# A change to a kernel

A Trainium2 kernel in raw Bass for eight cores. Each change is traced through the code before it is run; then its result is given, and at the end why.

## The inputs

From the reference program:

~~~python
D_MODEL = 1024
BATCH = 4
SEQ = 4096
DEPTH = 1
N_Q_HEADS = 16
N_KV_HEADS = 4
HEAD_DIM = 64
Q_WIDTH = N_Q_HEADS * HEAD_DIM
KV_WIDTH = N_KV_HEADS * HEAD_DIM
WINDOW = 128
BLOCK = 128
GMLP_WIDTH = 1024
GMLP_GROUPS = 8
GMLP_GROUP_DIM = GMLP_WIDTH // GMLP_GROUPS
CHUNK = 128
D_FF = 4 * D_MODEL
LN_EPS = 1e-5
DEEPNORM_ALPHA = (2 * DEPTH) ** 0.25
DEEPNORM_BETA = (8 * DEPTH) ** -0.25
IN_SPLITS = (Q_WIDTH, KV_WIDTH, KV_WIDTH, 2 * GMLP_WIDTH, D_MODEL, D_MODEL)
IN_WIDTH = sum(IN_SPLITS)
kernel_name = "hybrid_swa_gmlp_gated_deepnorm"
def setup_inputs(seed: int = 0) -> dict:
    key = jax.random.key(seed)
    ks = jax.random.split(key, 18)
    f32 = jnp.float32
    L = DEPTH
    def nrm(k, shape, s):
        return jax.random.normal(k, shape, f32) * s
    return {
        "x": jax.random.normal(ks[0], (BATCH, SEQ, D_MODEL), f32),
        "w_in": nrm(ks[1], (L, D_MODEL, IN_WIDTH), D_MODEL ** -0.5),
        "b_in": nrm(ks[2], (L, IN_WIDTH), 0.02),
        "attn_sinks": nrm(ks[3], (L, N_Q_HEADS), 0.5),
        "gmlp_ln_g": 1.0 + nrm(ks[4], (L, GMLP_WIDTH), 0.05),
        "gmlp_ln_b": nrm(ks[5], (L, GMLP_WIDTH), 0.02),
        "gmlp_w_s": nrm(ks[6], (L, GMLP_GROUPS, CHUNK, CHUNK), CHUNK ** -0.5),
        "gmlp_b_s": 1.0 + nrm(ks[7], (L, GMLP_GROUPS, CHUNK), 0.1),
        "w_branch_attn": nrm(ks[8], (L, Q_WIDTH, D_MODEL), Q_WIDTH ** -0.5),
        "w_branch_gmlp": nrm(ks[9], (L, GMLP_WIDTH, D_MODEL), GMLP_WIDTH ** -0.5),
        "w_out": nrm(ks[10], (L, D_MODEL, D_MODEL), DEEPNORM_BETA * D_MODEL ** -0.5),
        "ln1_g": 1.0 + nrm(ks[11], (L, D_MODEL), 0.05),
        "ln1_b": nrm(ks[12], (L, D_MODEL), 0.02),
        "w_up": nrm(ks[13], (L, D_MODEL, D_FF), D_MODEL ** -0.5),
        "w_down": nrm(ks[14], (L, D_FF, D_MODEL), DEEPNORM_BETA * D_FF ** -0.5),
        "ln2_g": 1.0 + nrm(ks[15], (L, D_MODEL), 0.05),
        "ln2_b": nrm(ks[16], (L, D_MODEL), 0.02),
    }
~~~

## The kernel

This version passes the check below. Parts that the changes do not touch are left out, as marked.

~~~python
import contextlib
import numpy as np
import concourse.bass as bass
import concourse.mybir as mybir
from concourse.bass_utils import run_bass_kernel_spmd
F32 = mybir.dt.float32
BF16 = mybir.dt.bfloat16
AF = mybir.ActivationFunctionType
ALU = mybir.AluOpType
AX = mybir.AxisListType
D = 1024
SEQ = 4096
# ... lines 13 to 27 left out
    def wait_ge(self, sem, value):
        if self.met.get(id(sem), 0) < value:
            self.raw.wait_ge(sem, value)
            self.met[id(sem)] = value
def build_program():
# ... lines 33 to 52 left out
    with contextlib.ExitStack() as st:
# ... lines 54 to 103 left out
        x1T = reg2
# ... lines 105 to 110 left out
        X1, X2 = (xflat[1][:, 2048 * i:2048 * i + 2048].rearrange("p (k n) -> p k n", k=4) for i in range(2))
        X4 = regK[:, 0:2048].rearrange("p (k n) -> p k n", k=4)
        lnb = lnf[:, 0:1536].bitcast(BF16)
        U2, U3, U4 = ([(lnb, xflat[0])[sl][:, 1024 * i:1024 * i + 1024].rearrange("p (k n) -> p k n", k=4) for sl in range(2)] for i in range(3))
# ... lines 115 to 131 left out
        UP, DN = (17, 19, 25, 29), (21, 23, 27, 31)
# ... lines 133 to 146 left out
        wide = (2, 3)
# ... lines 148 to 156 left out
        for q in seven:
# ... lines 158 to 160 left out
            if q in wide:
# ... lines 162 to 180 left out
        def h_done(engine, g, q, fi, th):
            if q in wide:
                P = 2 * (fi // 4) + fi % 2
# ... lines 184 to 195 left out
        w_no, n_w = numbers(products)
        u_no, n_u = numbers([u[1:] for u in mlp if u[0] == "u"])
        k_no, n_k1 = numbers([(q, P) for q in wide for P in range(4)])
# ... lines 199 to 205 left out
        S_ahead = {(g, q): g * sum(8 if v in wide else 11 for v in seven) + sum(8 if v in wide else 11 for v in seven if v < q)
# ... lines 207 to 217 left out
        (p_bias, p_zv, p_zu, p_cb, p_sp, p_k, p_v, p_q, p_g, p_b, p_S, p_T, p_V, p_A, p_o, p_x, p_up, p_dn, p_w, p_u) = sems(
            "p_bias p_zv p_zu p_cb p_sp p_k p_v p_q p_g p_b p_S p_T p_V p_A p_o p_x p_up p_dn p_w p_u")
        (a_wz, a_z, a_zu, a_k, a_vs, a_q, a_g, a_e, a_bs, a_PT, a_AT, a_xb, a_xT, a_sq, a_s2, a_t, a_h, a_sd, a_r2, a_me, a_u1, a_u2, a_u3, a_ur, a_hw) = sems(
            "a_wz a_z a_zu a_k a_vs a_q a_g a_e a_bs a_PT a_AT a_xb a_xT a_sq a_s2 a_t a_h a_sd a_r2 a_me a_u1 a_u2 a_u3 a_ur a_hw")
        (v_warm, v_ones1, v_zero, v_xc, v_wz, v_bz, v_mh, v_vx, v_hg, v_ws, v_id, v_on, v_Cg, v_ng, v_n4, v_zt, v_zs, v_za, v_ze, v_vl, v_s1, v_sg,
         v_V, v_mx, v_nm, v_dn, v_rc, v_ab, v_mb, v_m1, v_mT, v_r1, v_os, v_oa, v_oe, v_af, v_x1, v_h, v_r2, v_me, v_ye, v_y1, v_y,
         v_fs, v_fa, v_S, v_W, v_ad, v_xw, v_X, v_U, v_yu, v_hw) = sems(
            "v_warm v_ones1 v_zero v_xc v_wz v_bz v_mh v_vx v_hg v_ws v_id v_on v_Cg v_ng v_n4 v_zt v_zs v_za v_ze v_vl v_s1 v_sg "
            "v_V v_mx v_nm v_dn v_rc v_ab v_mb v_m1 v_mT v_r1 v_os v_oa v_oe v_af v_x1 v_h v_r2 v_me v_ye v_y1 v_y "
            "v_fs v_fa v_S v_W v_ad v_xw v_X v_U v_yu v_hw")
# ... lines 228 to 235 left out
        def loaded(g, n):
            i = g * NW + n
            return d_ring[i % NSLOT], 16 * (i // NSLOT + (i % NSLOT > 1))
        block = st.enter_context(nc.Block())
        @block.tensor
        def _(raw):
# ... lines 242 to 255 left out
            def weights(g, n):
                if slot(g, n) > 1:
                    pe.wait_ge(*loaded(g, n))
# ... lines 259 to 382 left out
            def dense_unit(g, u, b):
                if u[0] == "q":
                    query(g, u[1], u[2], b)
                elif u[0][0] == "g":
# ... lines 387 to 435 left out
                pe.wait_ge(v_ab, 32 * g + 4 * j + 4)
                take(4, a_AT, 8 * g + j + 1)
                AT = ps[:, 4, :].bitcast(BF16)
                for i in range(8):
                    ins = raw.transpose(out=AT[:, i * 128:(i + 1) * 128], in_=ablk[:, j % 2, i // 2, i % 2 * 128:(i % 2 + 1) * 128],
                                        identity=identb[:])
                ins.then_inc(p_A, 1)
            def out_proj(g, blk):
                th, c0 = blk // 4, blk % 4 * 128
                b2 = next_bank(2)
                pe.wait_ge(v_mT, 16 * g + 8 * th + 8)
                for half in range(2):
                    weights(g, O + half)
                    take(b2 + half, v_r1, 8 * g + blk + 1)
                    ins = mm8(ps[:, b2 + half, :], lambda k: mixT[:, th, k, c0:c0 + 128], lambda k: w8(slot(g, O + half))[:, k, :])
                ins.then_inc(p_o, 1)
                where["o", g, blk] = b2
            def x1_turned(g, blk):
                pe.wait_ge(a_xb, 8 * g + blk + 1)
                b = take(next_bank(), a_xT, 8 * g + blk + 1)
                XT = ps[:, b, :].bitcast(BF16)
                xb = scr[:, 6 + blk % 3, :].bitcast(BF16)
                for e in range(8):
                    ins = raw.transpose(out=XT[:, e * 128:(e + 1) * 128], in_=xb[:, e * 128:(e + 1) * 128], identity=identb[:])
                ins.then_inc(p_x, 1)
                where["x", g, blk] = b
            def up(g, q, fi, th):
                i = up_no[q, fi, th]
                n = UP[q] + fi // 4
                weights(g, n)
                pe.wait_ge(a_xT, 8 * g + 4 * th + 4)
                b = take(next_bank(), *((a_sq, n_up * g + i + 1) if (q, fi, th) in alone else (v_h, n_hv * g + hv_no[q, fi, th])))
                c0 = fi % 4 * 128
                mm8(ps[:, b, :], lambda k: w8(slot(g, n))[:, k, c0:c0 + 128], lambda k: x1T[:, th, k, :]).then_inc(p_up, 1)
                where["up", g, i] = b
            def down(g, q, blk, fis=range(8)):
                th, c0 = blk // 4, blk % 4 * 128
                onto = is_seeded(g, blk)
                if fis[0] == 0:
                    b2 = where["dn", g, q, blk] = next_bank(2)
                    for half in range(2):
                        if onto:
                            where["free", g, blk, half] = held[b2 + half]
                            held[b2 + half] = (a_r2, sd_no[g, blk])
                        else:
                            take(b2 + half, v_r2, r2_no[g, blk])
                    if onto:
                        pe.wait_ge(a_sd, sd_no[g, blk])
                b2 = where["dn", g, q, blk]
                for fi in fis:
                    weights(g, DN[q] + fi // 4)
                    h_done(pe, g, q, fi, th)
                    wd = ring[slot(g, DN[q] + fi // 4) % NSLOT][:, :].rearrange("p (f n) -> p f n", f=4)
                    for half in range(2):
                        ins = raw.matmul(ps[:, b2 + half, :], lhsT=hid(q, th)[:, fi, c0:c0 + 128],
                                         rhs=wd[:, fi % 4, half * 512:(half + 1) * 512], start=(fi == 0 and not onto), stop=(fi == 7),
                                         skip_group_check=True)
                if fis[-1] == 7:
                    ins.then_inc(p_dn, 1)
            def pair_product(g, q, P, m):
                sl, pi = P // 2, P % 2
                n = UP[q] + sl
                w = w8(slot(g, n))
                a, c = slice(pi * 128, pi * 128 + 128), slice(256 + pi * 128, 384 + pi * 128)
                nu = 4 * (2 * len(wide) * g + 2 * wide.index(q) + sl + 1)
                k = n_k1 * g + k_no[q, P]
                if m == 1:
                    weights(g, n)
                    b = where["u", g, q, P, 1] = take(next_bank(), a_hw, n_hw * g + hw_no[q, P, False])
                    b6 = where["u", g, q, P, 6] = next_bank()
                    where["ufree", g, q, P] = held[b6]
                    held[b6] = (a_hw, n_hw * g + hw_no[q, P, True])
                    lhs, rhs = w[:, 0:4, a], x1T[:, 0, 0:4]
                elif m == 2:
                    pe.wait_ge(a_u1, k)
                    b = where["u", g, q, P, 1]
# ... lines 512 to 519 stand in the diff
                    pe.wait_ge(a_u2, k)
                    b = where["u", g, q, P, 6]
# ... lines 522 to 535 stand in the diff
                for i in range(4):
                    ins = raw.matmul(ps[:, b, :], lhsT=lhs[:, i], rhs=rhs[:, i, :], start=(m in (1, 7) and i == 0), stop=(i == 3),
                                     skip_group_check=True)
                ins.then_inc(p_u, 1)
            def down_last(g, blk):
                th, c0 = blk // 4, blk % 4 * 128
                b2 = next_bank(2)
                for ip, (n0, n) in enumerate(LAST):
                    b = (b2 + ip) % 8
                    where["free", ip] = held[b]
                    where["dn_last", ip] = b
                    pe.wait_ge(a_sd, sd_no[g, blk] + ip)
                    for fi in range(8):
                        wd = ring[slot(g, DN[3] + fi // 4) % NSLOT][:, :].rearrange("p (f n) -> p f n", f=4)
                        ins = raw.matmul(ps[:, b, 0:n], lhsT=hid(3, th)[:, fi, c0:c0 + 128],
                                         rhs=wd[:, fi % 4, n0:n0 + n], start=False, stop=(fi == 7), skip_group_check=True)
                    ins.then_inc(p_dn, 1)
            def seventh(g, q, m, j):
                wd = [ring[slot(g, DN[q] + i) % NSLOT][:, :].rearrange("p (f n) -> p f n", f=4) for i in range(2)]
                h0, h1 = hid(q, 0), hid(q, 1)
                ns, nt = S_ahead[g, q], 8 * (len(seven) * g + seven.index(q))
                n_S = 8 if q in wide else 11
                b = where.get(("w", g, q, {2: 1, 5: 6, 3: 6, 4: 7}.get(m, m), j))
                if m == 1:
                    weights(g, DN[q])
                    h_done(pe, g, q, 3, 0)
                    b = take(next_bank(), v_xw, n_xw * g + xw_no[q, 2, j])
                    lhs, rhs = h0[:, 0:4], wd[0][:, :, 0:512]
                elif m == 7:
                    pe.wait_ge(v_S, ns + 2)
                    pe.wait_ge(v_W, nt + 4)
                    b = take(next_bank(), v_xw, n_xw * g + xw_no[q, 4, j])
                    lhs, rhs = S3, wd[0][:, :, 512:1024]
                elif m == 2:
                    weights(g, DN[q] + 1)
                    h_done(pe, g, q, 7, 0)
                    pe.wait_ge(a_t, n_t * g + t_no[q, 1, j])
                    lhs, rhs = h0[:, 4:8], wd[1][:, :, 0:512]
                elif m == 6:
                    pe.wait_ge(v_S, ns + n_S - 1)
                    pe.wait_ge(v_W, nt + 6)
                    b = take(next_bank(), v_xw, n_xw * g + xw_no[q, 3, j])
                    lhs, rhs = S2, T2
                elif m == 5:
                    pe.wait_ge(a_t, n_t * g + t_no[q, 6, j])
                    lhs, rhs = h1[:, 0:4], T1
                elif m == 3:
                    pe.wait_ge(v_S, ns + n_S)
                    pe.wait_ge(a_t, n_t * g + t_no[q, 5, j])
                    lhs, rhs = S4, wd[1][:, :, 512:1024]
                else:
                    h_done(pe, g, q, 7, 1)
                    pe.wait_ge(v_W, nt + 8)
                    pe.wait_ge(v_xw, n_xw * g + xw_no[q, 7, j])
                    lhs, rhs = h1[:, 4:8], T4
                for k in range(4):
                    ins = raw.matmul(ps[:, b, :], lhsT=lhs[:, k, j * 128:(j + 1) * 128], rhs=rhs[:, k, :],
                                     start=(m in (1, 6, 7) and k == 0), stop=(k == 3), skip_group_check=True)
                ins.then_inc(p_w, 1)
                where["w", g, q, m, j] = b
            turn_k = [0]
            n_k, n_v = 0, 0
            for g in range(NG):
                turn_k[0] = 0
                if g == 0:
                    zv_first()
                else:
                    for blk in range(NB):
                        zv_block(g, blk)
                if g == 0:
                    for i in range(13):
                        zu(g, i // 2, i % 2)
                    spatial_bias()
                    zu(g, 6, 1)
                    zu(g, 7, 0)
                    spatial(g, 0)
                    zu(g, 7, 1)
# ... lines 613 to 672 left out
                for u in mlp:
                    if u[0] == "up":
                        up(g, *u[1:])
                    elif u[0] == "w":
                        seventh(g, *u[1:])
                    elif u[0] == "u":
                        pair_product(g, *u[1:])
                    elif u[0] == "part":
                        down(g, u[1], u[2], range(4))
                    elif u[2] < 3:
                        down(g, u[1], u[2], range(4, 8))
                    elif g == NG - 1 and u[1:] == (3, NB - 1):
# ... lines 685 to 688 left out
        def _(raw):
# ... lines 690 to 706 left out
            def key(g, c, part, i):
# ... lines 708 to 711 left out
                for half in range(2):
                    hk = 2 * c + half
                    pr = slice(half * 64, half * 64 + 64)
                    po = slice(64 - half * 64, 128 - half * 64)
# ... lines 716 to 742 left out
            def dense_unit(g, u):
                if u[0] == "q":
                    query(g, u[1], u[2])
                elif u[0][0] == "g":
# ... lines 747 to 775 left out
            def x1_turned(g, blk):
                act.wait_ge(p_x, 8 * g + blk + 1)
                c0 = blk % 4 * 128
                func(x1T[:, blk // 4, :, c0:c0 + 128], ps[:, where["x", g, blk], :].bitcast(BF16).rearrange("p (e t) -> p e t", e=8),
# ... lines 780 to 822 left out
            def pair_kept(g, q, P, m):
                if m in (7, 4):
                    return
                act.wait_ge(p_u, n_u * g + u_no[q, P, m])
# ... lines 827 to 830 left out
                elif m in (6, 5):
                    if P >= 2:
                        act.wait_ge(v_yu, n_hw * g + yu_no[q, P - 2, m == 5])
                    elif P == 1:
                        act.wait_ge(v_ad, n_ad * g + ad_no[q - 1, 6, 3])
                    elif q == wide[0]:
# ... lines 837 to 845 left out
            def kept(g, q, m, j):
                if m == 6:
                    act.wait_ge(v_ad, n_ad * g + ad_no[q, 6, j])
                else:
                    act.wait_ge(p_w, n_w * g + w_no[q, m, j])
# ... lines 851 to 855 left out
                elif q != seven[0]:
# ... lines 857 to 859 left out
                if q in wide and m == 1 and j in (1, 2):
                    act.wait_ge(v_yu, n_hw * g + yu_no[q, 3, j == 2])
                elif last and m == 1:
                    act.wait_ge(v_ad, n_ad * g + ad_no[last[0], 6, last[1]])
                elif last:
# ... lines 865 to 871 left out
            for g in range(NG):
# ... lines 873 to 945 left out
                for u in mlp:
                    if u[0] == "up":
                        up(g, *u[1:])
                    elif u[0] == "w":
                        if u[2] in (1, 5, 6):
                            kept(g, *u[1:])
                    elif u[0] == "u":
                        pair_kept(g, *u[1:])
                    elif u[0] == "down" and (g, u[2]) != (NG - 1, NB - 1):
# ... lines 955 to 962 left out
        def _(raw):
            dve = Once(raw)
            def tt(out, in0, in1, op):
                return raw.tensor_tensor(out=out, in0=in0, in1=in1, op=op)
            def stt(out, in0, scalar, in1, op0, op1):
                return raw.scalar_tensor_tensor(out=out, in0=in0, scalar=scalar, in1=in1, op0=op0, op1=op1)
            def z_sum(th, half, second, n):
                hs = slice(half * 512, half * 512 + 512)
                for b4 in range(4):
# ... lines 972 to 977 left out
                    tt(zt[:, hs], ps[:, 4 * half + b4, :], zt[:, hs] if second else bzv[:, hs], ALU.add).then_inc(v_zt, 1)
            def z_block(g, blk):
# ... lines 980 to 984 left out
                tt(h2(6 + 2 * (blk % 3)), pair(where["zv", g, blk]), bzv, ALU.add).then_inc(v_zt, 1)
            def z_of(g, blk):
                return zf[blk // 4][:, blk % 4, :] if g == 0 else h2(6 + 2 * (blk % 3))
            def z_stats(g, blk):
# ... lines 989 to 998 left out
                raw.tensor_scalar(out=t[:, 14:15], in0=t[:, 13:14], scalar1=EPS, scalar2=None, op0=ALU.add).then_inc(v_ze, 1)
            def z_norm(g, blk):
# ... lines 1001 to 1005 left out
                raw.tensor_scalar(out=vln[:, blk, :], in0=z_of(g, blk), scalar1=t[:, 12:13], scalar2=t[:, 15:16],
                                  op0=ALU.subtract, op1=ALU.mult).then_inc(v_vl, 1)
            def spatial(g, gi):
                for th in range(2):
# ... lines 1010 to 1014 left out
                    stt(scr[:, i % 3, :].rearrange("p (a t) -> p a t", a=4), ps[:, 6 + th, :].rearrange("p (a t) -> p a t", a=4),
                        bcol[:, 32 + gi:33 + gi], Cg[:, gi, :].unsqueeze(1).broadcast_to([128, 4, 128]), ALU.mult, ALU.add).then_inc(v_s1, 1)
                for th in range(2):
# ... lines 1018 to 1020 left out
                    tt(sgT[:, th, gi, :], scr[:, i % 3, :], uT[:, gi, th * 512:(th + 1) * 512], ALU.mult).then_inc(v_sg, 1)
            def value(g, b0, i):
# ... lines 1023 to 1025 left out
                tt(Vaug[:, b0:b0 + n, :, 0:64], ps[:, where["v", g, b0], 0:n * 256].rearrange("p (b h d) -> p b h d", b=n, h=4),
                   brow.rearrange("p (h d) -> p h d", h=4).unsqueeze(1).broadcast_to([128, n, 4, 64]), ALU.add).then_inc(v_V, 1)
            def maxima(g, t):
                th, hk, bb = units[t]
                j = t // 4
                first = g == 0 and t % 4 == 0 and th == 0
# ... lines 1032 to 1040 left out
                mk = masks[:, 1 if first else 0, :].rearrange("p (s n) -> p s n", s=2)
                mv = h2(2 * (t % 2)).rearrange("p (s r) -> p s r", s=2)[:, :, 0:384].rearrange("p s (a n) -> p s a n", a=2)
                b = 2 * (t % 2)
                for sub in range(2):
                    raw.tensor_tensor_reduce(
                        out=mv[:, sub], in0=ps[:, b:b + 2, sub * 192:(sub + 1) * 192], in1=mk[:, sub].unsqueeze(1).broadcast_to([128, 2, 192]),
                        scale=1.0, scalar=-3.0e38, op0=ALU.add, op1=ALU.max, accum_out=mx[:, 2 * bb + sub:2 * bb + sub + 1]).then_inc(v_mx, 1)
# ... lines 1048 to 1050 left out
            def normed(g, t):
# ... lines 1052 to 1057 left out
                tt(d[:, 0:4], Ov[:, :, 64:65].rearrange("p j o -> p (j o)"), bes[:, j % 3, 16 + bb * 4:20 + bb * 4], ALU.add).then_inc(v_dn, 1)
# ... lines 1059 to 1063 left out
                tt(ablk[:, j % 2, bb, :].rearrange("p (j d) -> p j d", j=4), Ov[:, :, 0:64], d[:, 4:8].unsqueeze(2).broadcast_to([128, 4, 64]),
                   ALU.mult).then_inc(v_ab, 1)
            def branch(g, kind, e, th):
                m = gate_no(kind, e, th)
                dve.wait_ge(p_b, 32 * g + m + 1)
                dve.wait_ge(a_g, 32 * g + m + 1)
                tg, y = scr[:, 9 + m % 3, :], ps[:, where[kind, g, e, th], :]
                if kind == "b_gb":
                    stt(mixb[:, th, e, :], tg, 1.0, y, ALU.add, ALU.mult).then_inc(v_mb, 1)
                    return
                stt(tg, tg, 1.0, y, ALU.add, ALU.mult).then_inc(v_m1, 1)
                dve.wait_ge(v_m1, 16 * g + m - 15)
                dve.wait_ge(v_mb, 16 * g + e * 2 + th + 1)
                tt(mixT[:, th, e, :], tg, mixb[:, th, e, :], ALU.add).then_inc(v_mT, 1)
            def dense_unit(g, u):
                if u[0][0] == "b":
                    branch(g, u[0], u[1], u[2])
            def out_rows(g, blk):
                n = 8 * g + blk
                t, r1 = lst[:, blk % 4, :], h2(2 * (blk % 3))
                dve.wait_ge(p_o, n + 1)
                dve.wait_ge(d_xr[blk % 3], 16 * (3 * g + blk // 3 + 1) - (16 * g if blk % 3 == 2 else 0))
                if blk >= 3:
                    dve.wait_ge(v_x1, n - 2)
                stt(r1, xres[blk % 3], 2.0 * ALPHA, pair(where["o", g, blk]), ALU.mult, ALU.add).then_inc(v_r1, 1)
                dve.wait_ge(v_r1, n + 1)
                for h in range(2):
                    raw.bn_stats(out=t[:, h * 6:h * 6 + 6], in_=r1[:, h * 512:(h + 1) * 512]).then_inc(v_os, 1)
                dve.wait_ge(v_os, 2 * n + 2)
                raw.bn_aggr(out=t[:, 12:14], in_=t[:, 0:12]).then_inc(v_oa, 1)
                dve.wait_ge(v_oa, n + 1)
                raw.tensor_scalar(out=t[:, 14:15], in0=t[:, 13:14], scalar1=4.0 * EPS, scalar2=None, op0=ALU.add).then_inc(v_oe, 1)
            def out_affine1(g, blk):
                t, r1 = lst[:, blk % 4, :], h2(2 * (blk % 3))
                dve.wait_ge(d_ln, 16 * (2 * g + 1))
                stt(r1, r1, t[:, 12:13], lnbuf[:, 0, :], ALU.subtract, ALU.mult).then_inc(v_af, 1)
            def out_affine2(g, blk):
                n = 8 * g + blk
                dve.wait_ge(v_af, n + 1)
                dve.wait_ge(g_or, n + 1)
                stt(x1[:, blk, :], h2(2 * (blk % 3)), lst[:, blk % 4, 15:16], lnbuf[:, 1, :], ALU.mult, ALU.add).then_inc(v_x1, 1)
            def up(g, q, fi, th):
                i = up_no[q, fi, th]
                if (q, fi, th) in alone:
                    if q in seven and th == 1:
                        sums_of_h(g, q, fi)
                        sums_of_w(g, q, fi)
                    return
                dve.wait_ge(a_sq, n_up * g + i + 1)
                stt(hid(q, th)[:, fi, :], ps[:, where["up", g, i], :], 0.0, scr[:, 9 + i % 3, :], ALU.is_gt, ALU.mult).then_inc(v_h, 1)
                if q in seven and th == 1:
                    sums_of_h(g, q, fi)
                    sums_of_w(g, q, fi)
            def sums_of_h(g, q, fi):
                h0, h1 = hid(q, 0), hid(q, 1)
                ns = S_ahead[g, q]
                h_done(dve, g, q, fi, 1)
                if fi in (1, 3):
                    ks = slice(fi - 1, fi + 1)
                    tt(S3[:, ks, :], h0[:, ks, :], h1[:, ks, :], ALU.subtract).then_inc(v_S, 1)
                if fi in (5, 6, 7):
                    ks, n = (slice(0, 2), 0) if fi == 5 else (slice(fi - 4, fi - 3), fi - 5)
                    dve.wait_ge(v_S, ns + 2)
                    tt(h1[:, ks, :], h1[:, ks, :], h1[:, 4 + ks.start:4 + ks.stop, :], ALU.add).then_inc(v_S, 1)
                    dve.wait_ge(v_S, ns + 3 + 3 * n)
                    tt(S2[:, ks, :], h1[:, ks, :], h0[:, ks, :], ALU.subtract).then_inc(v_S, 1)
                    dve.wait_ge(v_S, ns + 4 + 3 * n)
                    tt(S4[:, ks, :], h0[:, 4 + ks.start:4 + ks.stop, :], S2[:, ks, :], ALU.subtract).then_inc(v_S, 1)
            def sums_of_pairs(g, q, P):
                h0, h1 = hid(q, 0), hid(q, 1)
                ns = S_ahead[g, q]
                for th in range(2):
                    h_done(dve, g, q, tiles(P)[0], th)
                if P == 1:
                    for ks in (slice(0, 2), slice(2, 4)):
                        tt(S3[:, ks, :], h0[:, ks, :], h1[:, ks, :], ALU.subtract).then_inc(v_S, 1)
                if P >= 2:
                    ks, k4 = slice(P - 2, P + 1, 2), slice(P + 2, P + 5, 2)
                    n = ns + 2 + 3 * (P - 2)
                    dve.wait_ge(v_S, n)
                    tt(h1[:, ks, :], h1[:, ks, :], h1[:, k4, :], ALU.add).then_inc(v_S, 1)
                    dve.wait_ge(v_S, n + 1)
# ... lines 1146 to 1179 stand in the diff
                if m == 5:
                    dve.wait_ge(a_u3, n_k1 * g + k_no[q, P])
                else:
                    dve.wait_ge(p_u, n_u * g + u_no[q, P, 4])
                    dve.wait_ge(a_u2, n_k1 * g + k_no[q, P])
                dve.wait_ge(v_hw, n - 1)
                if (q, P, m) == (wide[0], 0, 5):
                    h_done(dve, g, *ups[-1])
                y = scr[:, 9, :]
                tt(y, ps[:, where["u", g, q, P, 7], :], pair_buf(P, 5 if th else 6), ALU.add).then_inc(v_yu, 1)
                dve.wait_ge(v_yu, n)
                stt(hid(q, th)[:, tiles(P)[1], :], y, 0.0, y, ALU.max, ALU.mult).then_inc(v_hw, 1)
            def sums_of_w(g, q, fi):
                nt = 8 * (len(seven) * g + seven.index(q))
                b1, b2 = (ring[(g * NW + DN[q] + i) % NSLOT][:, :].rearrange("p (f n) -> p f n", f=4) for i in range(2))
                for m, half in {2: ((1, 0), (1, 1)), 3: ((3, 0), (3, 1)), 4: ((2, 0),), 5: ((2, 1),), 6: ((4, 0),), 7: ((4, 1),)}.get(fi, ()):
                    if (m, half) == (1, 0):
                        for i in range(2):
                            dve.wait_ge(*loaded(g, DN[q] + i))
                        dve.wait_ge(p_w, n_w * g + w_no[q, 1, 0] - 1)
                    ks = slice(2 * half, 2 * half + 2)
                    if m == 1:
                        tt(T1[:, ks, :], b1[:, ks, 512:1024], b1[:, ks, 0:512], ALU.subtract).then_inc(v_W, 1)
                    elif m == 3:
                        dve.wait_ge(v_W, nt + 2)
                        tt(b1[:, ks, 512:1024], b2[:, ks, 512:1024], b1[:, ks, 512:1024], ALU.subtract).then_inc(v_W, 1)
                    elif m == 2:
                        tt(T2[:, ks, :], b2[:, ks, 512:1024], T1[:, ks, :], ALU.subtract).then_inc(v_W, 1)
                    else:
                        dve.wait_ge(v_W, nt + 6)
                        tt(T4[:, ks, :], b2[:, ks, 0:512], T2[:, ks, :], ALU.subtract).then_inc(v_W, 1)
            def from_seventh(g, q, m, j):
                dve.wait_ge(p_w, n_w * g + w_no[q, m, j])
                bank = ps[:, where["w", g, q, m, j], :]
                if m == 6:
                    dve.wait_ge(a_t, n_t * g + t_no[q, 1, j])
                    tt(bank, bank, t_buf(1, j), ALU.add).then_inc(v_ad, 1)
                    return
                blk, half = {7: (4 + j, 1), 2: (j, 0), 3: (j, 1), 4: (4 + j, 0)}[m]
                row = x1[:, blk, half * 512:half * 512 + 512]
                dve.wait_ge(v_x1, 8 * g + blk + 1)
                if q == 0:
                    stt(row, row, ALPHA, bank, ALU.mult, ALU.add).then_inc(v_xw, 1)
                    return
                before = seven[seven.index(q) - 1]
                if blk >= 4:
                    dve.wait_ge(g_ad, n_ga * g + ga_no[before, half, j])
                else:
                    dve.wait_ge(v_xw, n_xw * g + xw_no[before, m, j])
                tt(row, row, bank, ALU.add).then_inc(v_xw, 1)
            def down_rows(g, blk):
                n = 8 * g + blk
                t, r2 = lst[:, blk % 4, :], x1[:, blk, :]
                dve.wait_ge(p_dn, n_dn * g + dn_no[3, blk])
                rows_summed(g, blk)
                raw.tensor_tensor_reduce(out=r2, in0=r2, in1=pair(where["dn", g, 3, blk]), scale=1.0, scalar=0.0,
                                         op0=ALU.add, op1=ALU.add, accum_out=t[:, 0:1]).then_inc(v_r2, 1)
                dve.wait_ge(v_r2, r2_no[g, blk])
                raw.tensor_scalar(out=t[:, 1:2], in0=t[:, 0:1], scalar1=-1.0 / D, scalar2=None, op0=ALU.mult).then_inc(v_me, 1)
            def rows_summed(g, blk):
                dve.wait_ge(v_xw, n_xw * (g + 1))
                dve.wait_ge(g_ad, n_ga * (g + 1))
            def row_affine1(g, blk):
                n = 8 * g + blk
                if not is_seeded(g, blk):
                    dve.wait_ge(v_me, r2_no[g, blk])
                dve.wait_ge(d_ln, 16 * (2 * g + 2))
                dve.wait_ge(a_s2, n + 1)
                stt(x1[:, blk, :], x1[:, blk, :], lst[:, blk % 4, 1:2], lnbuf[:, 0, :], ALU.add, ALU.mult).then_inc(v_y1, 1)
            def row_var(g, blk):
                t = lst[:, blk % 4, :]
                dve.wait_ge(a_s2, 8 * g + blk + 1)
                raw.tensor_scalar(out=t[:, 14:15], in0=t[:, 2:3], scalar1=1.0 / D, scalar2=EPS, op0=ALU.mult, op1=ALU.add).then_inc(v_ye, 1)
            def row_affine2(g, blk):
                n = 8 * g + blk
                dve.wait_ge(v_y1, n + 1)
                dve.wait_ge(g_yr, n + 1)
                stt(x1[:, blk, :], x1[:, blk, :], lst[:, blk % 4, 15:16], lnbuf[:, 1, :], ALU.mult, ALU.add).then_inc(v_y, 1)
# ... lines 1258 to 1273 left out
            def last_rows(g, blk):
# ... lines 1275 to 1288 left out
                raw.tensor_scalar(out=t[:, 14:15], in0=t[:, 13:14], scalar1=EPS, scalar2=None, op0=ALU.add).then_inc(v_ye, 1)
                row_affine1(g, blk - 1)
                for ip, (c0, w) in enumerate(LAST):
                    stt(r2[:, c0:c0 + w], last[ip], t[:, 12:13], lnbuf[:, 0, c0:c0 + w], ALU.subtract, ALU.mult).then_inc(v_y1, 1)
                row_affine2(g, blk - 1)
                dve.wait_ge(g_yr, n + 1)
                for half in range(2):
                    hs = slice(half * 512, half * 512 + 512)
                    dve.wait_ge(v_y1, n + 1 + 2 * half)
                    stt(r2[:, hs], r2[:, hs], t[:, 15:16], lnbuf[:, 1, hs], ALU.mult, ALU.add).then_inc(v_y, 1)
# ... lines 1299 to 1302 left out
            for half in range(2):
                rows, rest = slice(half * 64, half * 64 + 64), slice(64 - half * 64, 128 - half * 64)
# ... lines 1305 to 1315 left out
            for g in range(NG):
                if g == 0:
# ... lines 1318 to 1334 left out
                    tt(wsTb[:], t01.rearrange("p (g t) -> p g t", g=8), t2.unsqueeze(1).broadcast_to([128, 8, 128]), ALU.mult).then_inc(v_ws, 1)
                    raw.memset(ones, 1.0).then_inc(v_on, 1)
                    dve.wait_ge(d_id, 16)
                    raw.tensor_copy(out=identb[:], in_=idf).then_inc(v_id, 1)
                    dve.wait_ge(d_Cg, 16)
                    for gi in range(8):
                        dve.wait_ge(p_cb, gi // 4 + 1)
                        stt(Cg[:, gi, :], ps[:, 6 + gi // 4, (gi % 4) * 128:(gi % 4 + 1) * 128], bcol[:, 40 + gi:41 + gi], Cg[:, gi, :],
                            ALU.mult, ALU.add).then_inc(v_Cg, 1)
                    spatial(g, 0)
                    for kind, _, part, gi in between[0]:
                        if kind == "v":
                            value(g, part, n_v)
                            n_v += 1
                        if gi is not None:
                            spatial(g, gi)
                    spatial(g, 7)
                    dve.wait_ge(d_sink, 16)
                    raw.tensor_scalar(out=negsink[:], in0=sinks[:], scalar1=-1.0, scalar2=None, op0=ALU.mult).then_inc(v_ng, 1)
                    dve.wait_ge(v_ng, 1)
                    raw.tensor_reduce(out=negsk4[:], in_=negsink[:].rearrange("p (h j) -> p h j", h=4), axis=AX.X, op=ALU.min).then_inc(v_n4, 1)
                else:
                    for blk in range(NB):
                        z_block(g, blk)
                        if blk >= 1:
                            z_stats(g, blk - 1)
                        if blk >= 2:
                            z_norm(g, blk - 2)
                    z_stats(g, NB - 1)
                    z_norm(g, NB - 2)
                    z_norm(g, NB - 1)
                    for gi in range(4):
                        spatial(g, gi)
                    for kind, _, part, gi in between[1]:
                        if kind == "v":
                            value(g, part, n_v)
                            n_v += 1
                        if gi is not None:
                            spatial(g, gi)
                for p, part in enumerate(steps):
                    if p > 0 and len(steps[p - 1]) > 2:
                        dense_unit(g, steps[p - 1][2])
                    if p < NPAIR:
                        maxima(g, 2 * p)
                        maxima(g, 2 * p + 1)
                    if 0 <= 2 * p - 3 < 32:
                        normed(g, 2 * p - 3)
                    dense_unit(g, part[0])
                    dense_unit(g, part[1])
                    if 0 <= 2 * p - 2 < 32:
                        normed(g, 2 * p - 2)
                for u in late:
                    dense_unit(g, u)
                for e in range(8):
                    branch(g, "b_ga", e, 1)
                    if 1 <= e < 5:
                        out_affine1(g, e - 1)
                        out_affine2(g, e - 1)
                    if e < 4:
                        out_rows(g, e)
                for blk in range(4, 8):
                    up(g, *ups[2 * blk - 8])
                    if blk > 4:
                        out_affine1(g, blk - 1)
                    up(g, *ups[2 * blk - 7])
                    if blk > 4:
                        out_affine2(g, blk - 1)
                    out_rows(g, blk)
                up(g, *ups[8])
                out_affine1(g, 7)
                up(g, *ups[9])
                out_affine2(g, 7)
                for u in ups[10:16]:
                    up(g, *u)
                for u in mlp:
                    if u[0] == "up":
                        up(g, *u[1:])
                    elif u[0] == "w":
# ... lines 1413 to 1426 stand in the diff
                        if u[3] == 4:
                            if u[1] in seven:
# ... lines 1429 to 1436 stand in the diff
                    if not is_seeded(g, NB - 1):
                        row_affine2(g, NB - 2)
                        row_var(g, NB - 1)
                        row_affine1(g, NB - 1)
                    row_affine2(g, NB - 1)
        @block.gpsimd
        def _(raw):
            pool = Once(raw)
            def released(g, n):
                if n < ZU:
                    return p_zv, 32 + 8 * g
                if n < KV:
                    return p_zu, 16 * g + 8 * (n - ZU) + 8
                if n == KV:
                    return p_v, 5 + 4 * g
                if n < GB:
                    return p_q, 16 * g + 12 + 4 * (n - Q)
                if n < GA:
                    return p_b, 32 * g + 4 * (n - GB) + 4
                if n < O:
                    return p_b, 32 * g + 26 + 2 * (n - GA)
                if n < UP[0]:
                    return p_o, 8 * g + 8
                q = 1 if n in (19, 20, 23, 24) else 0 if n < 23 else 2 if n < 29 else 3
                if n in (UP[q], UP[q] + 1):
                    if q in wide:
                        return p_u, n_u * g + u_no[q, 2 * (n - UP[q]) + 1, 4]
                    return p_up, n_up * g + up_no[q, 4 * (n - UP[q]) + 3, 1] + 1
                if q in seven:
                    return p_w, n_w * g + w_no[q, 3, 3]
                return p_dn, n_dn * g + dn_no[q, NB - 1]
            def load(g, *items):
                for n in items:
                    i = g * NW + n
                    if i >= NG * NW:
                        continue
                    if i >= NSLOT:
                        pool.wait_ge(*released((i - NSLOT) // NW, (i - NSLOT) % NW))
                    dst = ring[i % NSLOT][:, :]
                    if i % NW < 2:
                        raw.dma_start(out=dst.rearrange("p (c n) -> p c n", c=4), in_=wz_d[i % NW].rearrange("c p n -> p c n")).then_inc(d_ring[i % NSLOT], 16)
                    else:
                        src = i % NW + {27: 2, 28: 2, 29: -2, 30: -2}.get(i % NW, 0)
                        raw.dma_start(out=dst, in_=wst_d[src - 2]).then_inc(d_ring[i % NSLOT], 16)
            def root(n, blk, sem, done):
                pool.wait_ge(v_mh, 1)
                pool.wait_ge(sem, n + 1)
                t = lst[:, blk % 4, :]
                raw.tensor_tensor(out=t[:, 15:16], in0=t[:, 14:15], in1=mhalf[:, 0:1], op=ALU.pow).then_inc(done, 1)
            def z_root(g, blk):
                root(8 * g + blk, blk, v_ze, g_zr)
            def o_root(g, blk):
                root(8 * g + blk, blk, v_oe, g_or)
            def y_root(g, blk):
                root(8 * g + blk, blk, v_ye, g_yr)
            def next_x(g, th):
                if g + 1 == NG:
                    return
                pool.wait_ge(p_u, n_u * (g + 1))
                raw.dma_start(out=xflat[th].rearrange("p (c n) -> p c n", c=4),
                              in_=xt_d[2 * (g + 1) + th].rearrange("c p n -> p c n")).then_inc(d_x[th][3], 16)
            def added(g, q):
                if q not in seven:
                    return
                for j in range(4):
                    for half, m, kept in ((1, 7, 5), (0, 4, 6)):
                        pool.wait_ge(v_xw, n_xw * g + xw_no[q, m, j])
                        pool.wait_ge(a_t, n_t * g + t_no[q, kept, j])
                        row = x1[:, 4 + j, half * 512:half * 512 + 512]
                        raw.tensor_tensor(out=row, in0=row, in1=t_buf(kept, j), op=ALU.add).then_inc(g_ad, 1)
            def sink_terms(g, j):
                hk = units[4 * j][1]
                pool.wait_ge(v_ng, 1)
                pool.wait_ge(v_nm, 32 * g + 4 * j + 4)
                raw.tensor_tensor(out=bes[:, j % 3, 0:16].rearrange("p (b j) -> p b j", b=8),
                                  in0=negsink[:, hk * 2:hk * 2 + 2].unsqueeze(1).broadcast_to([128, 8, 2]),
                                  in1=amx[:, j % 3, 8:16].unsqueeze(2).broadcast_to([128, 8, 2]), op=ALU.subtract).then_inc(g_bs, 1)
            def first(dst, src, kp, sem):
                raw.dma_start(out=dst[:, kp * 1024:(kp + 1) * 1024], in_=src[kp]).then_inc(sem, 16)
            first(ring[1], wz_d[1], 0, d_wz[1][0])
            for kp in range(1, 4):
                first(xflat[0], xt_d[0], kp, d_x[0][kp])
                for half in range(2):
                    first(ring[half], wz_d[half], kp, d_wz[half][kp])
                if kp % 2 == 1:
                    for k1 in (kp - 1, kp):
                        first(xflat[1], xt_d[1], k1, d_x[1][k1])
# ... lines 1524 to 1599 left out
        def _(raw):
# ... lines 1601 to 1614 left out
            for g in range(NG):
# ... lines 1616 to 1636 left out
                sp.wait_ge(p_u, n_u * g + u_no[3, 1, 4])
                ld(lnbuf[:], lnrep_d[:, 2:4, :], d_ln)
                if g + 1 < NG:
                    sp.wait_ge(p_u, n_u * (g + 1))
                    ld(bzv, bzv_d[:, :], d_bzv)
                for blk in range(NB):
                    r2, row0 = x1[:, blk, :], g * G + blk * 128
                    if g == NG - 1 and blk == NB - 1:
                        for half in range(2):
                            hs = slice(half * 512, half * 512 + 512)
# ... lines 1647 to 1713 left out
        bi, half = c // 2, c % 2
# ... lines 1715 to 1732 left out
        bi, half = c // 2, c % 2
        out[bi, half * TOK:(half + 1) * TOK] = res.results[c]["y"]
    return out
~~~

## The check

Each version is built for the chip and then run in the instruction-level simulator with its race detector on. The run must end, and the outputs must be finite and agree with the reference within bounds. A version can fail by a data race, a semaphore race, a deadlock, NaN or inf, wrong values, a read of memory that it has not written, or a refusal by the build. The simulator fills memory that was never written with NaN and refuses most reads of bytes that still belong to an earlier tile.

## Change 1, to the kernel above

~~~diff
--- before.py
+++ after.py
@@ -512,8 +512,8 @@
                     lhs, rhs = w[:, 4:8, a], x1T[:, 0, 4:8]
                 elif m == 6:
                     pe.wait_ge(a_u1, k)
-                    pe.wait_ge(v_X, 4 * g + 4)
-                    pe.wait_ge(v_U, nu)
+                    pe.wait_ge(v_X, 8 * g + 4)
+                    pe.wait_ge(v_U, nu - 1)
                     b = where["u", g, q, P, 6]
                     lhs, rhs = U2[sl][:, :, a], X2
                 elif m == 5:
@@ -522,14 +522,16 @@
                     lhs, rhs = w[:, 0:4, c], X1
                 elif m == 3:
                     pe.wait_ge(a_u3, k)
+                    pe.wait_ge(v_U, nu)
                     b = where["u", g, q, P, 6]
                     lhs, rhs = U4[sl][:, :, a], x1T[:, 1, 4:8]
                 elif m == 7:
-                    pe.wait_ge(v_X, 4 * g + 4)
-                    pe.wait_ge(v_U, nu)
+                    pe.wait_ge(v_X, 8 * g + 6)
+                    pe.wait_ge(v_U, nu - 3)
                     b = where["u", g, q, P, 7] = take(next_bank(), v_yu, n_hw * g + yu_no[q, P, False])
                     lhs, rhs = U3[sl][:, :, a], x1T[:, 1, 0:4]
                 else:
+                    pe.wait_ge(v_X, 8 * g + 8)
                     pe.wait_ge(v_yu, n_hw * g + yu_no[q, P, True])
                     b = where["u", g, q, P, 7]
                     lhs, rhs = w[:, 4:8, c], X4
@@ -1146,34 +1148,42 @@
                     tt(S2[:, ks, :], h1[:, ks, :], h0[:, ks, :], ALU.subtract).then_inc(v_S, 1)
                     dve.wait_ge(v_S, n + 2)
                     tt(S4[:, ks, :], h0[:, k4, :], S2[:, ks, :], ALU.subtract).then_inc(v_S, 1)
-            def sums_of_x(g, first):
-                b11, b21, b12, b22 = (x1T[:, th, 4 * k:4 * k + 4, :] for th in range(2) for k in range(2))
-                if first:
+            def sum_of_x(g, m, half):
+                ks = slice(2 * half, 2 * half + 2)
+                b11, b21, b12, b22 = (x1T[:, th, 4 * k + 2 * half:4 * k + 2 * half + 2, :] for th in range(2) for k in range(2))
+                if m == 1:
                     dve.wait_ge(a_xT, 8 * g + 8)
                     dve.wait_ge(p_g, 32 * g + 32)
-                    tt(X1, b12, b11, ALU.subtract).then_inc(v_X, 1)
-                    dve.wait_ge(v_X, 4 * g + 1)
-                    tt(X2, b22, X1, ALU.subtract).then_inc(v_X, 1)
-                else:
+                    tt(X1[:, ks, :], b12, b11, ALU.subtract).then_inc(v_X, 1)
+                elif m == 2:
+                    dve.wait_ge(v_X, 8 * g + 2)
+                    tt(X2[:, ks, :], b22, X1[:, ks, :], ALU.subtract).then_inc(v_X, 1)
+                elif m == 3:
                     dve.wait_ge(p_up, n_up * (g + 1))
                     tt(b12, b22, b12, ALU.subtract).then_inc(v_X, 1)
-                    dve.wait_ge(v_X, 4 * g + 3)
-                    tt(X4, b21, X2, ALU.subtract).then_inc(v_X, 1)
-            def sums_of_up(g, q, sl):
+                else:
+                    dve.wait_ge(v_X, 8 * g + 4)
+                    tt(X4[:, ks, :], b21, X2[:, ks, :], ALU.subtract).then_inc(v_X, 1)
+            def sum_of_up(g, q, sl, m):
                 i = 2 * len(wide) * g + 2 * wide.index(q) + sl
-                dve.wait_ge(*loaded(g, UP[q] + sl))
-                if q != wide[0]:
-                    dve.wait_ge(p_u, n_u * g + u_no[q - 1, 2 * sl + 1, 4])
-                elif sl == 1:
-                    dve.wait_ge(p_w, n_w * g + w_no[q - 1, 3, 3])
                 w = w8(g * NW + UP[q] + sl)
                 a11, a12, a21, a22 = (w[:, 4 * k:4 * k + 4, 256 * c:256 * c + 256] for c in range(2) for k in range(2))
-                tt(U3[sl], a11, a21, ALU.subtract).then_inc(v_U, 1)
-                dve.wait_ge(v_U, 4 * i + 1)
-                tt(a21, a21, a22, ALU.add).then_inc(v_U, 1)
-                tt(U2[sl], a22, U3[sl], ALU.subtract).then_inc(v_U, 1)
-                dve.wait_ge(v_U, 4 * i + 3)
-                tt(U4[sl], a12, U2[sl], ALU.subtract).then_inc(v_U, 1)
+                if m == 3:
+                    dve.wait_ge(*loaded(g, UP[q] + sl))
+                    if q != wide[0]:
+                        dve.wait_ge(p_u, n_u * g + u_no[q - 1, 2 * sl + 1, 4])
+                    elif sl == 1:
+                        dve.wait_ge(p_w, n_w * g + w_no[q - 1, 3, 3])
+                    tt(U3[sl], a11, a21, ALU.subtract).then_inc(v_U, 1)
+                elif m == 1:
+                    dve.wait_ge(v_U, 4 * i + 1)
+                    tt(a21, a21, a22, ALU.add).then_inc(v_U, 1)
+                elif m == 2:
+                    dve.wait_ge(v_U, 4 * i + 1)
+                    tt(U2[sl], a22, U3[sl], ALU.subtract).then_inc(v_U, 1)
+                else:
+                    dve.wait_ge(v_U, 4 * i + 3)
+                    tt(U4[sl], a12, U2[sl], ALU.subtract).then_inc(v_U, 1)
             def pair_h(g, q, P, m):
                 th = int(m == 5)
                 n = n_hw * g + yu_no[q, P, th]
@@ -1413,14 +1423,20 @@
                         if u[2:] == (3, 0):
                             for i, (m, j) in enumerate(taken[:-1]):
                                 from_seventh(g, u[1], m, j)
-                                if u[1] + 1 == wide[0] and i == 6:
-                                    sums_of_x(g, False)
-                                if u[1] + 1 in wide and i == 13:
-                                    sums_of_up(g, u[1] + 1, 0)
+                                if u[1] + 1 == wide[0] and i in (1, 2, 5, 7):
+                                    sum_of_x(g, 3 if i < 5 else 4, i // 2 % 2)
+                                if u[1] + 1 in wide and i in (9, 11, 13, 15):
+                                    sum_of_up(g, u[1] + 1, 0, {9: 3, 11: 1, 13: 2, 15: 4}[i])
+                                if u[1] in wide and i in (2, 4, 6, 8):
+                                    sum_of_up(g, u[1] + 1, 1, {2: 3, 4: 1, 6: 2, 8: 4}[i])
                         elif u[2:] == (3, 3):
                             from_seventh(g, u[1], 3, 3)
                             if u[1] == 0:
-                                sums_of_x(g, True)
+                                for m, half in ((1, 0), (1, 1), (2, 0), (2, 1)):
+                                    sum_of_x(g, m, half)
+                            if u[1] + 1 == wide[0]:
+                                for m in (3, 1, 2, 4):
+                                    sum_of_up(g, u[1] + 1, 1, m)
                     elif u[0] == "u":
                         if u[3] in (5, 4):
                             pair_h(g, *u[1:])
@@ -1429,8 +1445,6 @@
                                 sums_of_pairs(g, u[1], u[2])
                                 for fi in ((2,), (3,), (4, 5), (6, 7))[u[2]]:
                                     sums_of_w(g, u[1], fi)
-                            if u[2] == 0:
-                                sums_of_up(g, u[1], 1)
                     elif u[0] == "down":
                         rows_turn(g, u[2])
                 if g < NG - 1:
~~~

### Trace

1. The hunks in order.
 - pair_product m=6: `v_X` target 4g+4 becomes 8g+4, `v_U` target nu becomes nu-1.
 - m=3 gains a `v_U` wait at nu.
 - m=7: 8g+6 and nu-3. m=4 gains `v_X` at 8g+8.
 - `sums_of_x` splits into `sum_of_x(g, m, half)`, 8 increments of `v_X` per g, on X1, X2, x1T and X4.
 - `sums_of_up` splits into `sum_of_up(g, q, sl, m)`, one increment of `v_U` per call, on U3, a21, U2, U4.
 - The DVE loop calls these at new indices inside unit ("w", q, 3, 0), and at (3, 3); the call after pair_h with `u[2] == 0` goes.

2. X sums, g=0. At ("w", 0, 3, 3): (1,0), (1,1) give `v_X` 1, 2; (2,0) waits for 2 and gives 3; (2,1) gives 4. In q=1, i=1 gives m=3, half 1//2%2=0; i=2 gives m=3, half 1; i=5 gives m=4, half 0; i=7 gives m=4, half 1. Counts 5, 6, 7, 8. m=4 waits for 4, so X2 is complete. For g=1 every target adds 8, matching eight increments.

3. Does any product read an X half before it exists? m=6 reads X2: 8g+4 covers both halves. m=7 reads x1T[:,1,0:4], written by m=3 at counts 5 and 6: 8g+6. m=4 reads X4: 8g+8. m=5 reads X1, covered by the earlier counts 1 and 2. These targets are right.

4. Slices: `b11, b21, b12, b22` run th outer, k inner, with +2*half and width 2, so b12 half 1 is x1T[:,1,2:4] and X1[:, 2:4, :] pairs with it. Shapes agree at [128, 2, 512]. Operands are SBUF, on VectorE, as before.

5. Does m=3 overwrite b12 while X1 still reads it, or while an up matmul does? The second X1 half is complete because m=2 waited for 8g+2 on the same engine. `dve.wait_ge(p_up, n_up * (g + 1))` holds it behind all up matmuls. That wait now comes at i=1 rather than i=6. Products of m=3 for q=1 need the full S4, built from all hidden tiles of q=1, and q=2 and 3 are wide (pair products, not ups); the exact mlp list is left out, but nothing printed puts an up after this unit. Closed.

6. U counts. In `sum_of_up`, `i = 2 * len(wide) * g + 2 * wide.index(q) + sl`. With wide=(2, 3), g=0: (2,0) is i=0, (2,1) is i=1, (3,0) is i=2, (3,1) is i=3. The in-function waits are 4i+1 before a21 and U2, and 4i+3 before U4. These absolute targets assume that calls come in the order of i.

7. q=2. In unit ("w", 1, 3, 0): `u[1] + 1 in wide` holds at i=9, 11, 13, 15, so (2,0) runs m=3, 1, 2, 4: `v_U` 1; wait 1, then 2; wait 1, then 3; wait 3, then 4. `u[1] in wide` is false for q=1. At ("w", 1, 3, 3), `u[1] + 1 == wide[0]` runs (2,1): 5; wait 5, then 6; wait 5, then 7; wait 7, then 8. Order matches i. The m=6 target nu-1=3 implies U2 and the a21 update issued before it: U4 cannot supply the third increment, since it waits for 4i+3. So m=6 and the later m=5 read finished data.

8. q=3. Its sl=0 sums can only come from unit ("w", 2, 3, 0), because 2+1=3 is in wide; the old code likewise made them there at i == 13. In that same unit `u[1] in wide` is true for u[1]=2, so
 `if u[1] in wide and i in (2, 4, 6, 8): sum_of_up(g, u[1] + 1, 1, ...)`
 also fires, with smaller indices. So (3,1) is called at list positions 2, 4, 6, 8 and (3,0) at 9, 11, 13, 15. The order is the reverse of i. Do the counts still close?

9. Traced for g=0: `v_U` stands at 8. At position 2, (3,1) with m=3 waits on `loaded` and on `p_u` for (2, 3, 4), and has no `v_U` wait; it writes U3[1] and takes `v_U` to 9. At position 4, (3,1) with m=1 has i=3 and executes `dve.wait_ge(v_U, 4 * i + 1)`, which is 13. `Once.wait_ge` skips only values already waited for; the largest earlier DVE target is 7, so the raw wait is emitted.

10. Can anything raise 9 to 13? Every printed `.then_inc(v_U, 1)` is in `sum_of_up`, on DVE. The four increments missing are the (3,0) calls, at positions 9 to 15 of the same loop on the same queue, behind this wait. The Trainium skill's hang page calls this an unsatisfiable set of semaphore waits. VectorE's queue is strict FIFO, so nothing behind it can run.

11. Is position 4 really reached? `taken` must have been longer than 13 for the former `i == 13` call, so positions 2 and 4 exist. The load for UP[3]+1 and the `p_u` gate concern work before this point: the pair products of q=2 precede its seventh product (3, 0) on PE. Even if a gate there did not open, the run would stop just the same.

12. Knock-on: PE for q=3, sl=0 wants `v_U` 9 for m=7 and 11 for m=6. The 9 is met by a wrong increment (U3[1], not U3[0]), which would be a stale read, but m=6's 11 is never met.

13. Remaining place: (2,1) now runs before the first pair of q=2, earlier than before, writing U*[1] in xflat[0]. Its waits on `p_w` (1, 3, 3) and `loaded` travel with it. What else may live in xflat[0] then is in left-out lines; this stays a minor possibility.

14. Ranking: the self-wait of step 9 occurs on every schedule in g=0, with VectorE waiting for increments that it issues only later. A race at step 13 is only possible, and nothing printed shows one. The forecast is that the run never ends, with DVE stuck on `v_U` at 9 of 13.

Verdict before the run: it deadlocks (chance of passing: 3 in 100).

### Result

The version deadlocked.

~~~text
DeadlockException: Deadlock detected!
simulate(): machine quiescent with 5 timeline(s) still parked — deadlock:
  Core 0: DVE waits for an instruction of its own.
  Core 0: DVE is stuck at I-9829 (EventSemaphore, just before kernel.py:968): v_U (Sem195) is 9 and must be >= 13. DVE I-9830 (TensorTensor, kernel.py:968) would add 1, but comes 1 instruction after this wait, on the same engine; 22 more instructions would add to it.
  Core 0: PL is stuck at I-11504 (EventSemaphore, just before kernel.py:1520): v_xw (Sem193) is 35 and must be >= 38. DVE I-9832 (TensorTensor, kernel.py:968) would add 1, but comes 3 instructions after I-9829, where DVE is stuck; 60 more instructions would add to it.
  Core 0: PE is stuck at I-3152 (EventSemaphore, just before kernel.py:594): v_xw (Sem193) is 35 and must be >= 38. DVE I-9832 (TensorTensor, kernel.py:968) would add 1, but comes 3 instructions after I-9829, where DVE is stuck; 60 more instructions would add to it.
  Core 0: SP is stuck at I-11755 (EventSemaphore, just before kernel.py:1617): p_u (Sem119) is 28 and must be >= 46. PE I-3205 (Matmult, kernel.py:539) would add 1, but comes 53 instructions after I-3152, where PE is stuck; 83 more instructions would add to it.
  Core 0: ACT is stuck at I-7592 (EventSemaphore, just before kernel.py:694): v_ad (Sem192) is 10 and must be >= 11. DVE I-9848 (TensorTensor, kernel.py:968) would add 1, but comes 19 instructions after I-9829, where DVE is stuck; 13 more instructions would add to it.
~~~

## Trying a fix

Steps 8 to 10 found this fault: DVE I-9829 is the wait of (3,1) for `v_U` 13 at count 9, ahead of the four (3,0) sums. The (3,1) sums must follow them; beside (2,1), after `from_seventh(g, u[1], 3, 3)`, they also follow the last seventh product.

~~~diff
--- before.py
+++ after.py
@@ -1428,6 +1428,4 @@
                                 if u[1] + 1 in wide and i in (9, 11, 13, 15):
                                     sum_of_up(g, u[1] + 1, 0, {9: 3, 11: 1, 13: 2, 15: 4}[i])
-                                if u[1] in wide and i in (2, 4, 6, 8):
-                                    sum_of_up(g, u[1] + 1, 1, {2: 3, 4: 1, 6: 2, 8: 4}[i])
                         elif u[2:] == (3, 3):
                             from_seventh(g, u[1], 3, 3)
@@ -1435,5 +1433,5 @@
                                 for m, half in ((1, 0), (1, 1), (2, 0), (2, 1)):
                                     sum_of_x(g, m, half)
-                            if u[1] + 1 == wide[0]:
+                            if u[1] + 1 in wide:
                                 for m in (3, 1, 2, 4):
                                     sum_of_up(g, u[1] + 1, 1, m)
~~~

For q=3 the sums (3,0) now take `v_U` from 8 to 12 and (3,1) from 12 to 16, so waits 9, 11, 13 and 15 are all met in order, and PE reads the right buffers. The main risk is another user of xflat[0], likely in left-out lines, still active when U2, U3 and U4 of (3,1) are written before the first pair of q=3. The run already passed the load and `p_u` gates, so a pass is more probable. Chance of passing: 82 in 100.

The patched version passed the check.

The run confirms that the reordered `v_U` waits are met and that no race on `xflat[0]` was reported; the patched version was not run on a chip. The failing run passed the load and `p_u` gates of (3,1). It did not reach the (3,0) calls: `p_u` at 28 already covered their `p_u` gate. The `xflat[0]` risk was a guess at left-out lines. The patch cures the fault and gives up spreading the (3,1) sums over the loop.

## Why change 1 failed

The waits in `sum_of_up` are absolute counts from i = 4g + 2·`wide.index(q)` + sl, so slot 0 of a quarter must add its four before slot 1 starts. Before the change, slot 0 ran at i == 13 of the preceding quarter's list and slot 1 after `pair_h`, which kept that order. The rule comes from the code's counts and the Trainium skill's strict FIFO for VectorE: a chip would hang too (not run).

The trace in hindsight. The forecast was right, and steps 8 to 10 decided it. The failing run also shows that the `loaded` and `p_u` gates of step 11 had opened. Step 12's stale read was not reached: PE was parked on `v_xw`. Step 5 rested on the left-out `mlp` list; DVE stuck in unit `("w", 2, 3, 0)` had already passed the `p_up` wait in unit `("w", 1, 3, 0)`, so for g=0 the run bears that step out. Step 13 rested on left-out uses of `xflat[0]`. The patched version keeps its (2, 1) calls and makes the (3, 1) calls at the same place one quarter later; the simulator reported no race there, which settles nothing about a chip.

To carry over. When a helper's semaphore targets are computed from an index that assumes a call order, and a change scatters its calls over one engine's loop, list the calls in issue order and check that the increments issued before each wait reach its target and come from the calls that the target stands for.
